# A change to a kernel

A Trainium2 kernel in raw Bass. Each change is traced through the code before it is run; then its result is given, and at the end why.

## The inputs

From the reference program:

~~~python
D_MODEL = 1024
BATCH = 1
SEQ = 128
DEPTH = 1
DEC_BATCH = 1
DEC_SEQ = 512
PAST_LEN = 128
GRID_W = 64
D_MIX = D_MODEL
GLA_HEADS = 4
GLA_WIDTH = D_MIX // 2
GLA_DV = GLA_WIDTH // GLA_HEADS
GLA_DK = GLA_DV // 2
GLA_LOWRANK = 16
GLA_GATE_NORM = 16.0
GLA_CHUNK = 64
SGU_WIDTH = D_MIX - GLA_WIDTH
SGU_GROUPS = 4
SGU_CH = SGU_WIDTH // SGU_GROUPS
SGU_CHUNK = 128
N_EXPERTS = 16
EC_CAPACITY_FACTOR = 2
D_EXPERT = 2048
EPS = 1e-6
QK_W = GLA_HEADS * GLA_DK
OFF_Q = 0
OFF_K = OFF_Q + QK_W
OFF_V = OFF_K + QK_W
OFF_G = OFF_V + GLA_WIDTH
OFF_AF = OFF_G + GLA_WIDTH
OFF_AB = OFF_AF + GLA_LOWRANK
OFF_U = OFF_AB + GLA_LOWRANK
OFF_SV = OFF_U + SGU_WIDTH
D_IN = OFF_SV + SGU_WIDTH
kernel_name = "hybrid_gla_sgu_ecmoe_diffusion_step"
_drawn_inputs = setup_inputs
def setup_inputs(seed: int = 0) -> dict:
    key = jax.random.key(seed)
    ks = jax.random.split(key, 32)
    f32 = jnp.float32
    nrm = lambda i, shape, s: jax.random.normal(ks[i], shape, f32) * s
    st_shape = (DEC_BATCH, DEPTH, GLA_HEADS, GLA_DK, GLA_DV)
    return {
        "x_prompt": nrm(0, (BATCH, SEQ, D_MODEL), 1.0),
        "x_sample": nrm(1, (DEC_BATCH, DEC_SEQ, D_MODEL), 1.0),
        "state_gla_fwd": nrm(2, st_shape, 0.5),
        "state_gla_bwd": nrm(3, st_shape, 0.5),
        "c": nrm(4, (DEC_BATCH, D_MODEL), 1.0),
        "c_ctx": nrm(5, (D_MODEL,), 1.0),
        "ada_w": nrm(6, (DEPTH, D_MODEL, 6 * D_MODEL), 0.5 * D_MODEL ** -0.5),
        "ada_b": nrm(7, (DEPTH, 6 * D_MODEL), 0.02),
        "norm1_w": 1.0 + nrm(8, (DEPTH, D_MODEL), 0.02),
        "w_in": nrm(9, (DEPTH, D_MODEL, D_IN), D_MODEL ** -0.5),
        "gla_wa2_f": nrm(10, (DEPTH, GLA_LOWRANK, QK_W), GLA_LOWRANK ** -0.5),
        "gla_ba_f": nrm(11, (DEPTH, QK_W), 0.1),
        "gla_wa2_b": nrm(12, (DEPTH, GLA_LOWRANK, QK_W), GLA_LOWRANK ** -0.5),
        "gla_ba_b": nrm(13, (DEPTH, QK_W), 0.1),
        "gla_norm_w": 1.0 + nrm(14, (DEPTH, GLA_DV), 0.02),
        "sgu_norm_w": 1.0 + nrm(15, (DEPTH, SGU_WIDTH), 0.02),
        "sgu_ws": nrm(16, (DEPTH, SGU_GROUPS, SGU_CHUNK, SGU_CHUNK), SGU_CHUNK ** -0.5),
        "sgu_bs": 1.0 + nrm(17, (DEPTH, SGU_GROUPS, SGU_CHUNK), 0.02),
        "w_out": nrm(18, (DEPTH, D_MIX, D_MODEL), D_MIX ** -0.5),
        "norm2_w": 1.0 + nrm(19, (DEPTH, D_MODEL), 0.02),
        "router_w": nrm(20, (DEPTH, D_MODEL, N_EXPERTS), D_MODEL ** -0.5),
        "exp_w1": nrm(21, (DEPTH, N_EXPERTS, D_MODEL, D_EXPERT), D_MODEL ** -0.5),
        "exp_w3": nrm(22, (DEPTH, N_EXPERTS, D_MODEL, D_EXPERT), D_MODEL ** -0.5),
        "exp_w2": nrm(23, (DEPTH, N_EXPERTS, D_EXPERT, D_MODEL), D_EXPERT ** -0.5),
        "final_norm_w": 1.0 + nrm(24, (D_MODEL,), 0.02),
    }
def setup_inputs(seed=0):
    import zlib
    import numpy as np
    out = dict(_drawn_inputs(seed))
    spreads = {}
    factors = {'state_gla_fwd': 8.0,
     'state_gla_bwd': 8.0,
     'gla_norm_w': 8.0,
     'sgu_norm_w': 8.0,
     'sgu_bs': 8.0,
     'norm2_w': 8.0,
     'final_norm_w': 2.873}
    for name, (base, spread) in spreads.items():
        noise = np.random.default_rng([zlib.crc32(name.encode()), seed]).standard_normal(out[name].shape)
        drawn = base * np.exp(spread * noise) if base else spread * noise
        out[name] = __import__('jax').numpy.asarray(drawn.astype(out[name].dtype))
    for name, factor in factors.items():
        out[name] = (out[name] * factor).astype(out[name].dtype)
    return out
~~~

## The kernel

This version passes the check below. Parts that the changes do not touch are left out, as marked.

~~~python
from contextlib import ExitStack
import numpy as np
import concourse.bass as bass
from concourse import mybir
ALU = mybir.AluOpType
ACT = mybir.ActivationFunctionType
F32 = mybir.dt.float32
I32 = mybir.dt.int32
U32 = mybir.dt.uint32
AX_X = mybir.AxisListType.X
P = 128
D = 1024
KT = D // P
SAMPLE, PROMPT = 512, 128
TILES = (SAMPLE + PROMPT) // P
ST = SAMPLE // P
TOK = SAMPLE + PROMPT
HEADS, DK, DV = 4, 64, 128
CH = 64
CHUNKS = TOK // CH
SCH = SAMPLE // CH
LOWRANK = 16
GATE_NORM = 16.0
GROUPS = 4
EXPERTS = 16
FE = 2048
CAP_S, CAP_P = 2 * SAMPLE // EXPERTS, 2 * PROMPT // EXPERTS
SLOTS = CAP_S + CAP_P
# ... lines 29 to 31 left out
COL_QK, COL_V, COL_G, COL_A, COL_U, COL_SV = 0, 512, 1024, 1536, 1568, 2080
BANKS = 8
ADA_ORDER = list(range(12))
PAIRS = KT // 2
CHUNK_F = 4096
# ... lines 37 to 43 stand in the diff
    return 4 * (kt // 2) + kt % 2
def shape_constants():
# ... lines 46 to 48 left out
    ident = np.eye(P, dtype=np.float32)
    fwd = (same & (j <= i)).astype(np.float32)
    bwd = (same & (j > i)).astype(np.float32)
    keep = np.broadcast_to((np.arange(TOK) % CH != 0).astype(np.float32), (P, TOK))
    table = np.concatenate([ident, fwd, bwd, keep], axis=1).astype(np.float32)
# ... lines 54 to 58 left out
    token = np.arange(SAMPLE)[None, :]
    row_of = (token // GRID_W == np.arange(SAMPLE // GRID_W)[:, None]).astype(np.float32)
    col_of = (token[:, 0:P] % GRID_W == np.arange(GRID_W)[:, None]).astype(np.float32)
    return table, np.concatenate([emb(SAMPLE // GRID_W), row_of], axis=1), np.concatenate([emb(GRID_W), col_of], axis=1)
FRONT = {("cvec",): 1, ("posC",): 4, ("posR", 0): 5, ("posR", 1): 6, ("posR", 2): 7, ("posR", 3): 0, ("vec",): 1, ("adaF", 0): 1, ("adaG", 0): 6,
         ("xT", 0): 2, ("adaF", 1): 7, ("xT", 1): 3, ("adaG", 1): 6, ("xT", 2): 4, ("xT", 3): 5, ("qkS", 0): 1, ("qkS", 1): 2, ("qkS", 2): 0,
# ... lines 65 to 71 stand in the diff
    names = list(FRONT)
    names += [("qkP",), ("wsT",)]
    names += [("aS",), ("aP",)] + [("zS", h) for h in range(HEADS)] + [("zP",)]
# ... lines 75 to 84 stand in the diff
        if t == 2:
            names += [("mix", ST)]
        names += [("o", t - 1)] + ([("logit", t - 4)] if t >= 4 else []) + [("out", t - 2, 0)]
# ... lines 88 to 101 stand in the diff
    for name in names:
        bank = FRONT.get(name, PLACED.get(name))
# ... lines 104 to 108 left out
JOB, TRUNK_IN_BANK = job_numbers()
# ... lines 110 to 115 left out
PART = 32
# ... lines 117 to 121 left out
TRUNK_CHUNKS = [(ADA[0], 0), (ADA[1], 1), (("in", COL_QK), 2), (ADA[2], "first"), (ADA[3], "second"), (ADA[4], 0), (("in", COL_V), 1),
                (ADA[5], 2), (("in", COL_G), 0), (ADA[6], 1), (ADA[7], 2), (ADA[8], 1), (("in", COL_U), 0), (("in", COL_SV), 2), (ADA[9], 1),
                (("out", 0), 0), (("out", 512), 1), (ADA[10], 2), (ADA[11], 2)]
CHUNK_OF = {c: n for n, (c, slot) in enumerate(TRUNK_CHUNKS)}
# ... lines 126 to 129 left out
    before = [i for i in range(n) if CHUNK_SLOT[i] == slot]
# ... lines 131 to 134 left out
def trunk_kernel(nc, x_prompt, x_sample, s0_f, s0_b, c, c_ctx, ada_w, ada_b, norm1_w, w_in, wa2_f, ba_f,
                 wa2_b, ba_b, gla_norm_w, sgu_norm_w, sgu_ws, sgu_bs, w_out, norm2_w, router_w, w1, w3, w2,
                 final_norm_w, table, pos_row, pos_col, y_prompt, y_sample, new_f, new_b):
    with ExitStack() as ctx:
# ... lines 139 to 144 left out
        ident = consts[:, 0:P]
# ... lines 146 to 149 left out
        vecs = sb("vecs", 96)
        vecs2 = sb("vecs2", 3 * KT)[:].rearrange("p (i k) -> p i k", i=3)
        bias_two = sb("bias_two", EXPERTS)[0:2]
# ... lines 153 to 164 left out
        hT = feat[:].rearrange("p (k n) -> p k n", k=KT)
# ... lines 166 to 176 left out
        att = ring[:, up + 10240:up + 11264].rearrange("p (b h n) -> p b h n", b=2, h=HEADS)
# ... lines 178 to 180 left out
        pos_r = ring[0:SAMPLE // GRID_W, up:up + 1024]
        pos_c = ring[0:GRID_W, up + 1024:up + 1024 + 512 + P]
        both = sb("both", 15872)
# ... lines 184 to 186 left out
        states = both[:, 0:5120].rearrange("p (n h e) -> p n h e", n=CHUNKS, h=HEADS)
        xn = both[:, 0:5120].rearrange("p (t d) -> p t d", t=TILES)
        gate1_rows = both[:, 5120:7168].rearrange("p (w d) -> p w d", w=2)
        kd = both[:, 7680:10240].rearrange("p (t h d) -> p t h d", t=TILES, h=HEADS)
        a_up = both[:, 7680:8192].rearrange("p (h n) -> p h n", h=HEADS)
# ... lines 192 to 194 left out
        ws = both[:, 9216:9728].rearrange("p (g n) -> p g n", g=GROUPS)
        o_tok = both[:, 7680:8704].rearrange("p (b n) -> p b n", b=2)
        o_sq = both[:, 8704:9216]
        o_first = both[:, 7168:7680]
        out_tmp = both[:, 9216:10240].rearrange("p (b n) -> p b n", b=2)
# ... lines 200 to 222 stand in the diff
        xe_rows = both[0:SLOTS, 1536:2560]
        h_rows = both[:, 3584:5120].rearrange("p (r n) -> p r n", r=3)
        h = both[:, 5120:6656].rearrange("p (f n) -> p f n", f=FE // P)
        silu_h = both[:, 6656:7680].rearrange("p (b n) -> p b n", b=2)
        slot_tok = both[:, 7680:7696].bitcast(U32)
        slot_prob = both[:, 7712:7744].rearrange("p (i e) -> p i e", i=2)
        prob_now = both[:, 7744:7746]
        slot_out_p = both[:, 7746:7762].bitcast(U32)
        slot_first_s = both[:, 7762:7778].bitcast(U32)
        slot_first_p = both[:, 7778:7794].bitcast(U32)
        slot_quarter = both[:, 7794:7842].bitcast(U32).rearrange("p (r e) -> p r e", r=PARTS)
# ... lines 234 to 244 left out
        slot_half = both[:, 7842:7858].bitcast(U32)
        y_out = feat[:].rearrange("p (t d) -> p t d", t=TILES)
        y_pair = both[0:2 * PART, 14848:15872].rearrange("p (i n) -> p i n", i=2)
        def o_rows(t):
            return o_first if t == 0 else o_tok[:, t % 2, :]
# ... lines 250 to 255 left out
        def s_vn(t):
            return both[:, 7680 + 512 * t:8192 + 512 * t]
# ... lines 258 to 325 left out
        sguw_loaded = sem("sguw_loaded")
# ... lines 327 to 360 left out
        s_ready = sem("s_ready")
# ... lines 362 to 380 left out
        state_saved = sem("state_saved")
        def bank(n):
            return psum[:, n % BANKS, :]
        def wait_filled(eng, n):
            eng.wait_ge(psum_filled[n % BANKS], n // BANKS + 1)
        def wait_stored(eng, n):
            eng.wait_ge(psum_stored[n % BANKS], n // BANKS + 1)
        def wait_bank_free(pe, n):
            if n >= BANKS:
                wait_stored(pe, n - BANKS)
        def filled(ins, n):
            ins.then_inc(psum_filled[n % BANKS], 1)
        def stored(ins, n):
            ins.then_inc(psum_stored[n % BANKS], 1)
# ... lines 395 to 408 left out
        def wait_trunk_chunk(pe, n):
            slot = CHUNK_SLOT[n]
            if slot in EXTRA:
                pe.wait_ge(extra_loaded[slot], 16)
                return extra[slot].rearrange("p (k n) -> p k n", k=KT)
            pe.wait_ge(slot_loaded[slot], 16 * loads_up_to(n))
            return chunk(slot).rearrange("p (k n) -> p k n", k=KT)
# ... lines 416 to 419 left out
        def wait_trunk_chunk_read(sp, n):
            name, col = TRUNK_CHUNKS[n][0]
            if name == "ada" and col == 0:
                wait_filled(sp, JOB["adaF", 1])
            elif name == "ada" and col // 512 in SUMMED:
                sp.wait_ge(ada_step, 2 * KT * (col // 512 - 3))
            elif name == "ada" and col // 512 >= 10:
                sp.wait_ge(gate2_step, 2 * KT * (col // 512 - 9))
            elif name == "ada":
# ... lines 429 to 435 stand in the diff
        def wait_expert_chunk_read(sp, m, expert):
# ... lines 437 to 449 left out
        in_k = w_in[0].rearrange("(k p) n -> p k n", p=P)
# ... lines 451 to 457 stand in the diff
        def _(sp):
# ... lines 459 to 462 left out
            qk_slot = chunk(CHUNK_SLOT[CHUNK_OF["in", COL_QK]]).rearrange("p (k n) -> p k n", k=KT)
# ... lines 464 to 477 left out
            def load_expert_chunk(m, expert):
                slot = EXPERT_SLOT[m % RING]
                if m < 8:
                    which, k2 = EXPERT_CHUNKS[m]
                    src = (w1, w3)[which][0, bass.ds(expert, 1)].rearrange("a (p k) n -> p (a k) n", p=P)[:, 2 * k2:2 * k2 + 2, :]
                    dst = chunk(slot).rearrange("p (k n) -> p k n", k=2)
                else:
                    src = w2[0, bass.ds(expert, 1)].rearrange("a (p k) n -> p (a k) n", p=P)[:, (m - 8) * 4:(m - 8) * 4 + 4, :]
                    dst = chunk(slot).rearrange("p (k n) -> p k n", k=4)
                sp.dma_start(dst, src).then_inc(slot_loaded[slot], 16)
            for n, ((name, col), slot) in enumerate(TRUNK_CHUNKS):
# ... lines 489 to 492 left out
                src = {"ada": ada_k, "in": in_k, "out": out_k}[name][:, :, col:col + 512]
                sp.dma_start(chunk(slot).rearrange("p (k n) -> p k n", k=KT), src).then_inc(slot_loaded[slot], 16)
                if n == 5:
                    sp.dma_start(consts[:, P:], table[:, P:3 * P + TOK]).then_inc(consts_loaded, 16)
# ... lines 497 to 503 left out
                if n == 14:
                    sp.wait_ge(fin_ready, 1)
                    sp.dma_start(new_f[0, 0].rearrange("h d e -> d h e"), fin[0:DK, :, :]).then_inc(state_saved, 16)
                    sp.dma_start(new_b[0, 0].rearrange("h d e -> d h e"), fin[DK:P, :, :]).then_inc(state_saved, 16)
# ... lines 508 to 535 left out
            sp.wait_ge(state_saved, 32)
            sp.wait_ge(last_saved, 32)
        @block.gpsimd
        def _(pool):
# ... lines 540 to 544 left out
            for gr in range(4):
                lo = gr * PART
                pool.dma_start(a_up[lo:lo + LOWRANK, :, 0:DK], wa2_f[0].rearrange("r (h n) -> r h n", n=DK)).then_inc(wa_loaded, 16)
                pool.dma_start(a_up[lo + LOWRANK:lo + 2 * LOWRANK, :, DK:P], wa2_b[0].rearrange("r (h n) -> r h n", n=DK))\
                    .then_inc(wa_loaded, 16)
            pool.dma_start(w_a, in_k[:, :, COL_A:COL_A + 2 * LOWRANK]).then_inc(wa_loaded, 16)
# ... lines 551 to 557 stand in the diff
                pool.dma_start(gate1_sums[0:1, w, :], ada_b[:, 128 * GATE1:128 * GATE1 + D]).then_inc(gate1_bias_loaded, 16)
            wait_filled(pool, JOB["adaR", 3])
            nc.gpsimd.memset(att, 0.0).then_inc(pool_zeroed, 1)
            pool.wait_ge(ident_loaded, 16)
            nc.gpsimd.tensor_scalar(twice_diag, ident, 1.0, None, ALU.add).then_inc(twice_diag_ready, 1)
            pool.wait_ge(twice_diag_ready, 1)
            def double_diagonal(t):
                wait_stored(pool, JOB["attF", t])
                wait_stored(pool, JOB["attB", t])
                nc.gpsimd.tensor_tensor(att[:, t % 2, :, :], att[:, t % 2, :, :], twice_diag[:, None, :].to_broadcast([P, HEADS, P]), ALU.mult)\
# ... lines 568 to 585 left out
            for t in range(2):
                double_diagonal(t)
# ... lines 588 to 594 stand in the diff
                save_rows(t)
# ... lines 596 to 599 left out
            cols = [slice(half * 512, (half + 1) * 512) for half in range(2)]
            def prompt_gate(half):
                wait_stored(pool, JOB["out", ST, half])
                nc.gpsimd.tensor_tensor(out_tmp[:, half, :], out_tmp[:, half, :], gate1_rows[:, 1, cols[half]], ALU.mult).then_inc(residual_step, 1)
            prompt_gate(0)
            pool.wait_ge(residual_step, 1)
            nc.gpsimd.tensor_tensor(x[:, ST, cols[0]], x[:, ST, cols[0]], out_tmp[:, 0, :], ALU.add).then_inc(residual_step, 1)
            pool.wait_ge(xn2_saved, 16 * ST)
            wait_stored(pool, JOB["slotsS",])
            pool.indirect_dma_start(out=xe_rows[0:CAP_S, :], out_offset=None, in_=xn2_dram[0:SAMPLE, :],
                                    in_offset=bass.IndirectOffsetOnAxis(ap=slot_first_s[0:CAP_S, 0:1], axis=0)).then_inc(gathered, 16)
            prompt_gate(1)
            pool.wait_ge(residual_step, 3)
            nc.gpsimd.tensor_tensor(x[:, ST, cols[1]], x[:, ST, cols[1]], out_tmp[:, 1, :], ALU.add).then_inc(x1_ready, 1)
            save_rows(ST)
            pool.dma_start(final_w, final_norm_w.rearrange("(a n) -> a n", a=1).to_broadcast([P, D])).then_inc(final_loaded, 16)
# ... lines 616 to 652 left out
        def _(pe):
            def ada_product(c5, steps=range(2)):
                if c5 < PAIRS:
                    pe.wait_ge(ada_shift_loaded[c5], 16)
                w = wait_trunk_chunk(pe, CHUNK_OF["ada", 512 * c5])
# ... lines 658 to 666 left out
            def ada_first_product(half):
                pe.wait_ge(ada_first_loaded, 32)
                if half == 1:
                    pe.wait_ge(ada_second_loaded, 16)
                    wait_trunk_chunk(pe, CHUNK_OF["ada", 0])
# ... lines 672 to 704 left out
            def project(name, col, tiles=range(TILES)):
                w = wait_trunk_chunk(pe, CHUNK_OF["in", col])
                for t in tiles:
                    n = JOB[name, t]
                    wait_bank_free(pe, n)
                    for kt in range(KT):
                        mm = nc.tensor.matmul(bank(n), hT[:, kt, t * P:(t + 1) * P], w[:, kt, :],
                                              start=(kt == 0), stop=(kt == KT - 1))
                    filled(mm, n)
# ... lines 714 to 777 left out
            wait_trunk_chunk(pe, CHUNK_OF["in", COL_QK])
# ... lines 779 to 846 left out
            def gate2_products():
                pe.wait_ge(gate2_step, 4 * KT)
                n = JOB["g2",]
                wait_bank_free(pe, n)
                for half in range(2):
                    for w in range(2):
                        at = PART * (2 * half + w)
                        mm = nc.tensor.matmul(bank(n)[at:at + PART, :], ones.to_broadcast([P, PART]), gate2_sums(half, w), start=True, stop=True)
                filled(mm, n)
            def attention(t):
# ... lines 857 to 859 left out
                for hd in range(HEADS):
                    for d, n in enumerate(jobs):
                        mm = nc.tensor.matmul(bank(n)[:, hd * P:(hd + 1) * P], k[d * DK:(d + 1) * DK, hd, t * P:(t + 1) * P],
                                              q[d * DK:(d + 1) * DK, hd, t * P:(t + 1) * P], start=True, stop=True)
                        if hd == HEADS - 1:
                            filled(mm, n)
            def gla_out(t):
# ... lines 867 to 869 left out
                for hd in range(HEADS):
# ... lines 871 to 873 left out
                for hd in range(HEADS):
# ... lines 875 to 879 left out
                filled(mm, n)
            def mix_channels(t):
                n = JOB["mix", t]
# ... lines 883 to 890 stand in the diff
                n = JOB["g1",]
                wait_bank_free(pe, n)
                for w in range(2):
                    for half in range(2):
                        at = PART * (2 * w + half)
# ... lines 896 to 905 stand in the diff
            attention(1)
            wait_stored(pe, JOB["wsT",])
            project("sv", COL_SV, [0])
            sum_rows(9)
            project("sv", COL_SV, [1])
# ... lines 911 to 913 left out
            for t in range(2, TILES):
                project("sv", COL_SV, [t])
                mix_channels(t - 1)
            def spare_products(name, at, count):
                wait_bank_free(pe, JOB[(name,) + at])
                for i in range(count):
# ... lines 920 to 941 stand in the diff
            def by_row(rows):
                return rows.rearrange("p (m k) -> p k m", k=KT)
            def route_turn(t):
                pe.wait_ge(x1_ready, t + 1)
                for half in range(2):
                    n = JOB["hT", t, half]
                    wait_bank_free(pe, n)
                    for j in range(4):
                        kt = 4 * half + j
                        mm = nc.tensor.transpose(bank(n)[:, j * P:(j + 1) * P], by_row(x[:, t, :])[:, kt, :], ident)
                    filled(mm, n)
            def route_parts(t):
                n = JOB["lgT", t]
                wait_bank_free(pe, n)
                wait_stored(pe, JOB["hT", t, 0])
                wait_stored(pe, JOB["hT", t, 1])
                for i in range(2):
                    for gr in range(4):
                        kt = 4 * i + gr
                        mm = nc.tensor.matmul(bank(n)[gr * PART:(gr + 1) * PART, 0:P], router_amp[:, kt].rearrange("p w e -> p (w e)"), h2T[:, kt, :],
                                              start=(i == 0), stop=(i == 1))
                filled(mm, n)
            def route_sum(t):
# ... lines 965 to 967 left out
                wait_stored(pe, JOB["lgT", t])
# ... lines 969 to 975 left out
            def route_bias():
                wait_stored(pe, JOB["bias_two",])
# ... lines 978 to 987 left out
            for t in range(2, TILES + 1):
# ... lines 989 to 995 left out
                mix_out(t - 2, 0)
# ... lines 997 to 1002 left out
                mix_out(t - 2, 1)
# ... lines 1004 to 1006 left out
                if t >= 3:
                    route_parts(t - 3)
            route_turn(ST - 1)
            route_sum(ST - 2)
            spare_products("hT", (ST, 0), 1)
            route_parts(ST - 1)
            route_sum(ST - 1)
            mix_turn(ST)
            spare_products("hT", (ST, 0), 1)
            pe.wait_ge(probs_ready, 1)
            n = JOB["pS",]
            wait_bank_free(pe, n)
            for t in range(2):
                three = probs[:, t:t + 3, :].rearrange("p t e -> p (t e)")
                mm = nc.tensor.transpose(bank(n)[0:PART + EXPERTS, t * P:(t + 1) * P], three, ident)
            filled(mm, n)
            def sample_slots():
                pe.wait_ge(top_rows_ready, 1)
                n = JOB["slotsS",]
                wait_bank_free(pe, n)
                filled(nc.tensor.transpose(bank(n)[:, 0:EXPERTS], top_rows[:, 0, :], ident[0:EXPERTS, 0:EXPERTS]), n)
            gate2_products()
            mix_out(ST, 0)
            mix_out(ST, 1, (4, sample_slots))
            spare_products("lgT", (ST,), 3)
            pe.wait_ge(gathered, 16)
            for half in range(2):
                n = JOB["XS", half]
                wait_bank_free(pe, n)
                for j in range(4):
                    kt = 4 * half + j
                    mm = nc.tensor.transpose(bank(n)[:, j * CAP_S:(j + 1) * CAP_S], by_row(xe_rows[0:CAP_S, :])[:, kt, :],
                                             ident[0:CAP_S, 0:CAP_S])
                filled(mm, n)
# ... lines 1041 to 1043 left out
            def prompt_probs():
# ... lines 1045 to 1047 left out
                filled(nc.tensor.transpose(bank(n)[0:EXPERTS, 0:P], probs[:, ST, 0:EXPERTS], ident), n)
            def all_slots():
# ... lines 1050 to 1052 left out
                for i in range(9):
                    mm = nc.tensor.transpose(bank(n)[:, i * EXPERTS:(i + 1) * EXPERTS], top_rows[:, i, :], ident[0:EXPERTS, 0:EXPERTS])
# ... lines 1055 to 1063 left out
            def expert_products(expert, first=False, last=False):
# ... lines 1065 to 1098 left out
                if first:
                    behind = {(0, 0, 0): [lambda: route_parts(ST)], (0, 0, 1): [lambda: route_sum(ST)], (0, 1, 0): [prompt_probs],
# ... lines 1101 to 1160 left out
        def _(act):
# ... lines 1162 to 1166 left out
            act.dma_start(ident, table[:, 0:P]).then_inc(ident_loaded, 16)
            for row, src in vec_sources:
                act.dma_start(vec_rows[row:row + src.shape[0], 0:src.shape[1]], src).then_inc(c_loaded if row < C_ROWS else vecs_loaded, 16)
            act.dma_start(vec_rows[V_BA:V_BA + HEADS, DK:P], ba_b.rearrange("a (h n) -> (a h) n", n=DK)).then_inc(vecs_loaded, 16)
# ... lines 1171 to 1226 left out
            for m in range(5):
                n = JOB["qkS", m] if m < 4 else JOB["qkP",]
                wait_filled(act, n)
                for mm in ([m] if m < 4 else range(4)):
                    dst, scale = (q, DK ** -0.5) if mm < 2 else (k, 1.0)
                    for hh in range(2):
                        for half in range(2):
                            src = bank(n)[hh * DK:(hh + 1) * DK, :] if m < 4 else bank(n)[hh * DK:(hh + 1) * DK, mm * P:(mm + 1) * P]
# ... lines 1235 to 1263 left out
            for t in range(TILES):
                n = JOB["kd", t]
                wait_filled(act, n)
                stored(nc.scalar.copy(kd[:, t, :, :], bank(n).rearrange("p (h n) -> p h n", h=HEADS)), n)
            act.wait_ge(qe_ready, 1)
            act.wait_ge(ke_ready, 1)
            for ck in range(CHUNKS):
                n = JOB["ds", ck]
                wait_filled(act, n)
                src = bank(n).rearrange("p (h e) -> p h e", h=HEADS)
# ... lines 1274 to 1278 left out
                else:
                    dsts = [(slice(0, DK), fin[0:DK, :, :]), (slice(DK, P), states[DK:P, SCH, :, :])]
# ... lines 1281 to 1291 stand in the diff
                        for half in range(2):
                            at = PART * (2 * w + half)
# ... lines 1294 to 1312 stand in the diff
            def scale_rows(t):
                act.wait_ge(x1_recip, t + 1)
                nc.scalar.activation(x1_scale[:, t:t + 1], stats[:, 97:98], ACT.Sqrt).then_inc(x1_rs, 1)
                act.wait_ge(x1_rs, t + 1)
                nc.scalar.activation(xn2[:, t, :], x[:, t, :], ACT.Copy, scale=x1_scale[:, t:t + 1]).then_inc(xn2_ready, 1)
            def o_store(t):
# ... lines 1319 to 1325 stand in the diff
            def h2_store(t):
                n = JOB["hT", t, 0]
                wait_filled(act, n)
                if t > 0:
                    wait_filled(act, JOB["lgT", t - 1])
                stored(nc.scalar.copy(h2T[:, 0:4, :], bank(n).rearrange("p (k n) -> p k n", k=4)), n)
            for t in range(TILES):
                n = JOB["sv", t]
                wait_filled(act, n)
                stored(nc.scalar.activation(s_vn(t), bank(n), ACT.Gelu_apprx_tanh), n)
# ... lines 1336 to 1354 left out
            mix_store(ST)
            nc.scalar.activation(stats[:, 126:127], x1_scale[:, 0:1], ACT.Sqrt)
# ... lines 1357 to 1362 stand in the diff
                    nc.scalar.copy(gate2_s[PART * to:PART * (to + 1)], bank(n)[own])
                own = slice((2 * half + 1) * PART, (2 * half + 2) * PART)
                for to in (half, half + 2):
                    ins = nc.scalar.copy(gate2_p[PART * to:PART * (to + 1)], bank(n)[own])
            stored(ins, n)
            for half in range(2):
                n = JOB["out", ST, half]
                wait_filled(act, n)
                stored(nc.scalar.copy(out_tmp[:, half, :], bank(n)), n)
# ... lines 1372 to 1380 left out
            for j in range(4):
                kt = 4 + j
                ins = nc.scalar.activation(xe[:, kt, 0:CAP_S], bank(n)[:, j * CAP_S:(j + 1) * CAP_S], ACT.Identity,
# ... lines 1384 to 1412 left out
        def _(dve):
# ... lines 1414 to 1443 left out
            def sum_ada(c5):
# ... lines 1445 to 1452 left out
                if c5 in (8, 9):
                    wait_filled(dve, JOB["sum", 6 if c5 == 8 else 8])
# ... lines 1455 to 1601 left out
            def mask(t):
                for name, m in (("attF", mask_f), ("attB", mask_b)):
# ... lines 1604 to 1609 left out
                    stored(nc.vector.copy_predicated(att[:, t % 2, :, :], m[:, None, :].to_broadcast([P, HEADS, P]),
                                                     bank(n).rearrange("p (h n) -> p h n", h=HEADS)), n)
            def head_norm(t):
                ot, squares = o_rows(t), keep[:, 0:512] if t == 0 else o_sq
                wait_stored(dve, JOB["o", t])
                link(nc.vector.tensor_tensor(squares, ot, ot, ALU.mult))
                link(nc.vector.tensor_reduce(stats[:, 104:108], squares.rearrange("p (g n) -> p g n", g=HEADS), AX_X, ALU.add))
                mean_recip(stats[:, 104:108], stats[:, 104:108], DV, o_recip)
                dve.wait_ge(o_rs, t + 1)
                o3 = ot.rearrange("p (g n) -> p g n", g=HEADS)
                link(nc.vector.tensor_tensor(o3, o3, stats[:, 108:112, None].to_broadcast([P, HEADS, P]), ALU.mult))
# ... lines 1621 to 1624 left out
            mask(1)
# ... lines 1626 to 1638 stand in the diff
                                                    vecs2[:, 0, :, None].to_broadcast([P, KT, 2]), ALU.add, ALU.mult))
                dve.wait_ge(router_loaded, 16)
                for w in range(2):
                    ins = nc.vector.tensor_tensor(router_amp[:, :, w, :], router, amp2[:, :, w:w + 1].to_broadcast([P, KT, EXPERTS]), ALU.mult)
                ins.then_inc(router_amp_ready, 1)
            dve.wait_ge(sguw_loaded, 16)
            for t in range(TILES):
                wait_stored(dve, JOB["sv", t])
                sv = s_vn(t)
                link(nc.vector.tensor_tensor(sgu_sq, sv, sv, ALU.mult))
                link(nc.vector.tensor_reduce(stats[:, 80:84], sgu_sq.rearrange("p (g n) -> p g n", g=GROUPS), AX_X, ALU.add))
                mean_recip(stats[:, 80:84], stats[:, 80:84], P, sgu_recip)
                dve.wait_ge(sgu_rs, t + 1)
                sv3 = sv.rearrange("p (g n) -> p g n", g=GROUPS)
                nc.vector.tensor_tensor(sv3, sv3, stats[:, 84:88, None].to_broadcast([P, GROUPS, P]), ALU.mult)\
# ... lines 1654 to 1656 left out
                if t == 1:
# ... lines 1658 to 1661 left out
                    nc.vector.tensor_reduce(group_sum, ident.rearrange("p (g c) -> p c g", g=4), AX_X, ALU.add).then_inc(group_sum_ready, 1)
                    nc.vector.tensor_tensor(fold.rearrange("p (a n) -> p a n", a=2), ident[:, None, 0:CAP_S].to_broadcast([P, 2, CAP_S]),
                                            ident[:, None, CAP_S:P].to_broadcast([P, 2, CAP_S]), ALU.add).then_inc(fold_ready, 1)
            def residual(t, half):
                w = 0 if t < ST else 1
                n = JOB["out", t, half]
                cols = slice(half * 512, (half + 1) * 512)
# ... lines 1669 to 1678 left out
            def store_route(t):
                n = JOB["hT", t, 1]
                wait_filled(dve, n)
                if t > 0:
                    wait_filled(dve, JOB["lgT", t - 1])
                stored(nc.vector.tensor_copy(h2T[:, 4:8, :], bank(n).rearrange("p (k n) -> p k n", k=4)), n)
            def store_logit_parts(t):
                n = JOB["lgT", t]
                wait_filled(dve, n)
                if t > 0:
                    wait_filled(dve, JOB["logit", t - 1])
# ... lines 1690 to 1710 left out
            n = JOB["bias_two",]
            wait_filled(dve, n)
            stored(nc.vector.tensor_copy(bias_two, bank(n)[0:2, 0:EXPERTS]), n)
            for t in range(2, TILES + 1):
# ... lines 1715 to 1719 left out
                if t == 2:
                    mix_store(ST)
                    wait_stored(dve, JOB["g1",])
                    n = JOB["bias",]
                    wait_filled(dve, n)
# ... lines 1725 to 1731 stand in the diff
                    link(ins)
                sum_gate2(*((0, 0, 2), (0, 4, 6), (1, 0, 2), (1, 4, 8))[t - 2])
# ... lines 1734 to 1743 left out
            def softmax(lo, hi):
# ... lines 1745 to 1748 left out
                nc.vector.tensor_tensor(part, part, top[:, :, None].to_broadcast([P, n, EXPERTS]), ALU.subtract).then_inc(max_ready, 1)
# ... lines 1750 to 1779 left out
            wait_stored(dve, JOB["logit", ST - 1])
# ... lines 1781 to 1788 left out
            nc.vector.copy_predicated(top_rows[:, 0, 0:CAP_S], half_mask.bitcast(I32), first_at).then_inc(top_rows_ready, 1)
# ... lines 1790 to 1793 left out
            nc.vector.tensor_tensor(top_rows[:, 1, 0:CAP_S], own_val, half_val, ALU.max).then_inc(slots_ready, 1)
            nc.vector.tensor_tensor(top_rows[:, 1, CAP_S:P], own_val, half_val, ALU.max)
            xe_parts = ((slice(0, CAP_S), 0), (slice(CAP_S, SLOTS), 1))
            def modulate(src, half, own, parts=xe_parts):
                kt = slice(4 * half, 4 * half + 4)
                first, end = parts[0][0].start, parts[-1][0].stop
                src = src[:, 0:4 * (end - first)].rearrange("p (k n) -> p k n", k=4)
# ... lines 1801 to 1819 left out
            wait_stored(dve, JOB["logit", ST])
# ... lines 1821 to 1845 left out
            nc.vector.tensor_copy(top_rows[:, 2, PADDED:PADDED + CAP_P], top_val[0:EXPERTS, CAP_S:SLOTS]).then_inc(top_rows_ready, 1)
# ... lines 1847 to 1857 left out
            src = bank(n)[:, 0:KT * CAP_P].rearrange("p (k n) -> p k n", k=KT)
# ... lines 1859 to 1895 left out
            def expert_work(expert, last=False):
# ... lines 1897 to 1938 left out
                for half in range(2):
                    rows, cols = slice(PART * half, PART * (half + 1)), slice(512 * half, 512 * (half + 1))
# ... lines 1941 to 1948 left out
                for half in range(2):
                    rows, cols = slice(CAP_S * half, CAP_S * (half + 1)), slice(512 * half, 512 * (half + 1))
# ... lines 1951 to 1979 left out
~~~

## The check

Each version is built for the chip and then run in the instruction-level simulator with its race detector on. The run must end, and the outputs must be finite and agree with the reference within bounds. A version can fail by a data race, a semaphore race, a deadlock, NaN or inf, wrong values, a read of memory that it has not written, or a refusal by the build. The simulator fills memory that was never written with NaN and refuses most reads of bytes that still belong to an earlier tile.

## Change 1, to the kernel above

~~~diff
--- before.py
+++ after.py
@@ -37,7 +37,7 @@
 RING = 6
 TRUNK_RING = 3
 ZERO_PRODUCTS = 2
-V_C, V_CCTX, V_ADAB, V_N1, V_BS, V_BA, V_GLAW, V_ROWS = 0, 8, 16, 64, 72, 76, 80, 81
+V_C, V_CCTX, V_ADAB, V_N1, V_SGUW, V_BA, V_GLAW, V_ROWS = 0, 8, 16, 64, 72, 76, 80, 81
 C_ROWS = V_ADAB
 GATE1, SHIFT2, SCALE2, GATE2 = 16, 24, 32, 40
 def shift1(kt):
@@ -65,7 +65,7 @@
          ("qkS", 3): 3, ("adaR", 1): 6, ("adaT", 1): 7, ("xT", 4): 4, ("xT", 5): 5, ("adaR", 2): 6, ("adaT", 2): 7, ("xTp", 0): 6,
          ("xTp", 1): 7, ("xT", 6): 4, ("xT", 7): 5, ("adaR", 3): 6, ("adaT", 3): 7}
 SUMMED = range(4, 10)
-PLACED = {("mT", ST, 0): 7, ("mT", ST, 1): 3, ("pS",): 2, ("out", ST, 0): 0, ("out", ST, 1): 1,
+PLACED = {("mT", ST): 7, ("pS",): 2, ("out", ST, 0): 0, ("out", ST, 1): 1,
           ("slotsS",): 7, ("g2",): 6, ("hT", ST, 0): 5, ("hT", ST, 1): 4, ("lgT", ST): 7, ("XS", 0): 2, ("XS", 1): 6, ("logit", ST): 5,
           ("pP",): 5, ("slots",): 5, ("XP",): 6}
 def job_numbers():
@@ -75,10 +75,10 @@
     names += [("v", t) for t in range(TILES)]
     names += [("g", t) for t in range(TILES)] + [("sum", 6)]
     names += [("kd", 0), ("kd", 1), ("sum", 7)] + [("kd", t) for t in range(2, TILES)] + [("ds", n) for n in range(CHUNKS)]
-    names += [("u", 0), ("sum", 8)] + [("g1",)] + [("u", t) for t in range(1, TILES)]
+    names += [("uS", 0), ("sum", 8)] + [("g1",)] + [("uS", gr) for gr in range(1, GROUPS)] + [("uP",)]
     names += [(name, t) for t in range(2) for name in ("attF", "attB")]
     names += [("sv", 0), ("sum", 9), ("sv", 1), ("mix", 0), ("o", 0)] + [(name, t - i) for t in range(2, TILES) for i, name in enumerate(("sv", "mix"))]
-    names += [("bias_two",), ("mT", 0, 0), ("mT", 0, 1)]
+    names += [("bias_two",), ("mT", 0)]
     for t in range(2, TILES + 1):
         if t < TILES:
             names += [("attF", t), ("attB", t)]
@@ -88,14 +88,14 @@
         if t == 2:
             names += [("bias",)]
         if t < TILES:
-            names += [("mT", t - 1, 0), ("mT", t - 1, 1)]
+            names += [("mT", t - 1)]
         if t >= 3:
             names += [("hT", t - 3, 0), ("hT", t - 3, 1)]
         names += [("out", t - 2, 1)]
         if t >= 3:
             names += [("lgT", t - 3)]
     names += [("hT", ST - 1, 0), ("hT", ST - 1, 1), ("logit", ST - 2), ("lgT", ST - 1), ("logit", ST - 1)]
-    names += [("mT", ST, 0), ("mT", ST, 1), ("pS",), ("g2",), ("out", ST, 0), ("slotsS",), ("out", ST, 1)]
+    names += [("mT", ST), ("pS",), ("g2",), ("out", ST, 0), ("slotsS",), ("out", ST, 1)]
     names += [("XS", 0), ("XS", 1), ("hT", ST, 0), ("hT", ST, 1), ("lgT", ST), ("logit", ST)]
     names += [("pP",), ("slots",), ("XP",)]
     numbers, in_bank, turn = {}, [0] * BANKS, 4
@@ -200,23 +200,23 @@
         s = both[:, 10240:12800].rearrange("p (t n) -> p t n", t=TILES)
         gate1_sums = both[:, 10752:12800].rearrange("p (w d) -> p w d", w=2)
         ada_sums = both[:, 12800:14848].rearrange("p (b w n) -> p b w n", b=2, w=2)
-        mixT = both[:, 12800:14848].rearrange("p (b k n) -> p b k n", b=2, k=KT)
+        mixT = both[:, 12800:13824].rearrange("p (b k n) -> p b k n", b=2, k=HEADS)
         sgu_sq = both[:, 13824:14336]
         fin = both[:, 14336:14848].rearrange("p (h e) -> p h e", h=HEADS)
         ada_rows = both[:, 12800:13824].rearrange("p (b n) -> p b n", b=2)
         h2T = both[:, 14848:15872].rearrange("p (k n) -> p k n", k=KT)
         zeros = both[:, 14848:15360]
         wsT = both[:, 14848:15360].rearrange("p (g n) -> p g n", g=GROUPS)
-        sgu_w = both[:, 15360:15872]
+        sgu_b = both[:, 15360:15872]
         half_rows = slice(PART, PART + EXPERTS)
-        top_work = both[0:PART + EXPERTS, 10240:10496]
-        top_work_p = both[0:EXPERTS, 10496:10624]
-        top_at = both[0:PART + EXPERTS, 10880:10976].bitcast(U32)
-        top_val = both[0:PART + EXPERTS, 10976:11072]
-        half_val, half_at, first_at, half_mask = (both[0:EXPERTS, 10624 + CAP_S * i:10624 + CAP_S * (i + 1)] for i in range(4))
-        top_rows = both[0:EXPERTS, 11072:12224].rearrange("p (i n) -> p i n", i=9)
-        quarter_at = both[0:EXPERTS, 12224:12228].rearrange("p (a n) -> p a n", a=4)
-        assert 12228 <= 10240 + 512 * ST
+        top_rows = both[0:EXPERTS, 10240:11392].rearrange("p (i n) -> p i n", i=9)
+        quarter_at = both[0:EXPERTS, 11392:11396].rearrange("p (a n) -> p a n", a=4)
+        top_at = both[0:PART + EXPERTS, 11400:11496].bitcast(U32)
+        top_val = both[0:PART + EXPERTS, 11496:11592]
+        half_val, half_at, first_at, half_mask = (both[0:EXPERTS, 11592 + CAP_S * i:11592 + CAP_S * (i + 1)] for i in range(4))
+        top_work = both[0:PART + EXPERTS, 11848:12104]
+        top_work_p = both[0:EXPERTS, 12104:12232]
+        assert 11592 <= 10240 + 512 * (ST - 1) and 12232 <= 10240 + 512 * ST
         xe = both[:, 0:768].rearrange("p (k n) -> p k n", k=KT)
         xq = both[:, 768:1536].rearrange("p (r n) -> p r n", r=PARTS)
         xe_rows_p = both[0:CAP_P, 2560:3584]
@@ -429,7 +429,7 @@
                 wait_filled(sp, JOB["adaR", col // 512])
             elif name == "in":
                 last = {COL_QK: ("qkP",), COL_V: ("v", TILES - 1), COL_G: ("g", TILES - 1),
-                        COL_U: ("u", TILES - 1), COL_SV: ("sv", TILES - 1)}[col]
+                        COL_U: ("uP",), COL_SV: ("sv", TILES - 1)}[col]
                 wait_filled(sp, JOB[last])
             else:
                 wait_filled(sp, JOB["out", TILES - 1, col // 512])
@@ -451,7 +451,7 @@
         out_k = w_out[0].rearrange("(k p) n -> p k n", p=P)
         vec_sources = [(V_C, c.rearrange("a (k n) -> (a k) n", n=P)), (V_CCTX, c_ctx.rearrange("(k n) -> k n", n=P)),
                        (V_ADAB, ada_b.rearrange("a (k n) -> (a k) n", n=P)), (V_N1, norm1_w.rearrange("a (k n) -> (a k) n", n=P)),
-                       (V_BS, sgu_bs[0]), (V_GLAW, gla_norm_w),
+                       (V_SGUW, sgu_norm_w.rearrange("a (g n) -> (a g) n", n=P)), (V_GLAW, gla_norm_w),
                        (V_BA, ba_f.rearrange("a (h n) -> (a h) n", n=DK))]
         block = ctx.enter_context(nc.Block())
         @block.sync
@@ -551,7 +551,7 @@
             pool.dma_start(router, router_w[0].rearrange("(p k) e -> p k e", k=KT)).then_inc(router_loaded, 16)
             for i, src in enumerate((norm2_w[0], ada_b[0, 128 * SHIFT2:128 * SHIFT2 + D], ada_b[0, 128 * SCALE2:128 * SCALE2 + D])):
                 pool.dma_start(vecs2[:, i, :], src.rearrange("(p k) -> p k", k=KT)).then_inc(vecs2_loaded, 16)
-            pool.dma_start(sgu_w, sgu_norm_w.to_broadcast([P, 512])).then_inc(sguw_loaded, 16)
+            pool.dma_start(sgu_b, sgu_bs.rearrange("a g n -> a (g n)").to_broadcast([P, 512])).then_inc(sguw_loaded, 16)
             nc.gpsimd.memset(gate1_sums, 0.0).then_inc(gate1_zeroed, 1)
             pool.wait_ge(gate1_zeroed, 1)
             for w in range(2):
@@ -588,7 +588,7 @@
             pool.wait_ge(o_ready, 1)
             wait_filled(pool, JOB["sv", TILES - 1])
             clear_gate2(0)
-            wait_filled(pool, JOB["mT", 0, 0])
+            wait_filled(pool, JOB["mT", 0])
             clear_gate2(1)
             double_diagonal(2)
             for t in range(ST):
@@ -883,8 +883,8 @@
                 pe.wait_ge(sgu_vn_ready, t + 1)
                 wait_bank_free(pe, n)
                 for gr in range(GROUPS):
-                    mm = nc.tensor.matmul(bank(n)[:, gr * P:(gr + 1) * P], wsT[:, gr, :],
-                                          s_vn(t)[:, gr * P:(gr + 1) * P], start=True, stop=True)
+                    mm = nc.tensor.matmul(bank(n)[:, gr * P:(gr + 1) * P], s_vn(t)[:, gr * P:(gr + 1) * P],
+                                          wsT[:, gr, :], start=True, stop=True)
                 filled(mm, n)
             def gate1_products():
                 pe.wait_ge(ada_step, 4 * KT)
@@ -896,10 +896,28 @@
                         mm = nc.tensor.matmul(bank(n)[at:at + PART, :], ones.to_broadcast([P, PART]), gate1_sums[:, w, half * 512:(half + 1) * 512],
                                               start=True, stop=True)
                 filled(mm, n)
-            project("u", COL_U, [0])
+            def gate_channels(gr):
+                w = wait_trunk_chunk(pe, CHUNK_OF["in", COL_U])
+                n = JOB["uS", gr]
+                wait_bank_free(pe, n)
+                for kt in range(KT):
+                    mm = nc.tensor.matmul(bank(n), w[:, kt, gr * P:(gr + 1) * P], hT[:, kt, 0:SAMPLE], start=(kt == 0), stop=(kt == KT - 1))
+                filled(mm, n)
+            def gate_channels_prompt():
+                w = wait_trunk_chunk(pe, CHUNK_OF["in", COL_U])
+                n = JOB["uP",]
+                wait_bank_free(pe, n)
+                for gr in range(GROUPS):
+                    for kt in range(KT):
+                        mm = nc.tensor.matmul(bank(n)[:, gr * P:(gr + 1) * P], w[:, kt, gr * P:(gr + 1) * P], hT[:, kt, SAMPLE:TOK],
+                                              start=(kt == 0), stop=(kt == KT - 1))
+                filled(mm, n)
+            gate_channels(0)
             sum_rows(8)
             gate1_products()
-            project("u", COL_U, range(1, TILES))
+            for gr in range(1, GROUPS):
+                gate_channels(gr)
+            gate_channels_prompt()
             pe.wait_ge(qe_ready, 1)
             pe.wait_ge(ke_ready, 1)
             attention(0)
@@ -920,22 +938,20 @@
                     nc.tensor.matmul(bank(JOB[(name,) + at])[:, 0:3 * P], ident, consts[:, 0:3 * P], start=True, stop=True)
             def mix_turn(t):
                 pe.wait_ge(o_ready, t + 1)
+                n = JOB["mT", t]
+                wait_bank_free(pe, n)
+                for j in range(HEADS):
+                    mm = nc.tensor.transpose(bank(n)[:, j * P:(j + 1) * P], o_rows(t)[:, j * P:(j + 1) * P], ident)
+                filled(mm, n)
+            def mix_out(t, half, behind=None):
+                wait_stored(pe, JOB["mT", t])
                 pe.wait_ge(s_ready, t + 1)
-                for half in range(2):
-                    n = JOB["mT", t, half]
-                    wait_bank_free(pe, n)
-                    src = o_rows(t) if half == 0 else s[:, t, :]
-                    for j in range(4):
-                        mm = nc.tensor.transpose(bank(n)[:, j * P:(j + 1) * P], src[:, j * P:(j + 1) * P], ident)
-                    filled(mm, n)
-            def mix_out(t, half, behind=None):
-                wait_stored(pe, JOB["mT", t, 0])
-                wait_stored(pe, JOB["mT", t, 1])
                 w = wait_trunk_chunk(pe, CHUNK_OF["out", 512 * half])
                 n = JOB["out", t, half]
                 wait_bank_free(pe, n)
                 for kt in range(KT):
-                    mm = nc.tensor.matmul(bank(n), mixT[:, t % 2, kt, :], w[:, kt, :], start=(kt == 0), stop=(kt == KT - 1))
+                    mix = mixT[:, t % 2, kt, :] if kt < HEADS else s[:, t, (kt - HEADS) * P:(kt - HEADS + 1) * P]
+                    mm = nc.tensor.matmul(bank(n), mix, w[:, kt, :], start=(kt == 0), stop=(kt == KT - 1))
                     if behind is not None and kt == behind[0]:
                         behind[1]()
                 filled(mm, n)
@@ -1281,11 +1297,13 @@
                 for rows, dst in dsts:
                     ins = nc.scalar.copy(dst, src[rows])
                 stored(ins, n)
-            for t in range(TILES):
-                n = JOB["u", t]
+            wait_filled(act, JOB["g1",])
+            for gr in range(GROUPS):
+                n = JOB["uS", gr]
                 wait_filled(act, n)
-                stored(nc.scalar.activation(s[:, t, :], bank(n), ACT.Gelu_apprx_tanh), n)
-                if t == 0:
+                stored(nc.scalar.activation(s[:, 0:ST, gr * P:(gr + 1) * P], bank(n).rearrange("p (t n) -> p t n", t=ST),
+                                            ACT.Gelu_apprx_tanh), n)
+                if gr == 0:
                     n = JOB["g1",]
                     wait_filled(act, n)
                     for w in range(2):
@@ -1294,19 +1312,16 @@
                             for to in range(0, P, PART):
                                 ins = nc.scalar.copy(gate1_rows[to:to + PART, w, half * 512:(half + 1) * 512], bank(n)[at:at + PART])
                     stored(ins, n)
+            n = JOB["uP",]
+            wait_filled(act, n)
+            stored(nc.scalar.activation(s[:, ST, :], bank(n), ACT.Gelu_apprx_tanh), n)
             def mix_store(t):
-                n = JOB["mT", t, 0]
+                n = JOB["mT", t]
                 wait_filled(act, n)
-                if t == 1:
-                    act.wait_ge(state_saved, 32)
-                    act.wait_ge(s_ready, TILES)
                 if t >= 2:
                     wait_filled(act, JOB["out", t - 2, 1])
-                stored(nc.scalar.activation(mixT[:, t % 2, 0:4, :], bank(n).rearrange("p (k n) -> p k n", k=4), ACT.Identity,
+                stored(nc.scalar.activation(mixT[:, t % 2, :, :], bank(n).rearrange("p (k n) -> p k n", k=4), ACT.Identity,
                                             bias=0.0, scale=vecs[:, V_GLAW:V_GLAW + 1]), n)
-                n = JOB["mT", t, 1]
-                wait_filled(act, n)
-                stored(nc.scalar.copy(mixT[:, t % 2, 4:8, :], bank(n).rearrange("p (k n) -> p k n", k=4)), n)
             def square(t):
                 act.wait_ge(x1_ready, t + 1)
                 nc.scalar.activation(xn2[:, t, :], x[:, t, :], ACT.Square, accum_out=stats[:, 96:97]).then_inc(x1_squared, 1)
@@ -1319,7 +1334,7 @@
                 n = JOB["o", t]
                 wait_filled(act, n)
                 if t >= 3:
-                    wait_filled(act, JOB["mT", t - 2, 0])
+                    wait_filled(act, JOB["mT", t - 2])
                 stored(nc.scalar.copy(o_rows(t), bank(n)), n)
                 act.wait_ge(o_recip, t + 1)
                 nc.scalar.activation(stats[:, 108:112], stats[:, 104:108], ACT.Sqrt).then_inc(o_rs, 1)
@@ -1357,6 +1372,7 @@
             n = JOB["g2",]
             wait_filled(act, n)
             wait_filled(act, JOB["out", ST - 1, 1])
+            act.wait_ge(state_saved, 32)
             for half in range(2):
                 own = slice(2 * half * PART, (2 * half + 1) * PART)
                 for to in (2 * half, 2 * half + 1):
@@ -1626,13 +1642,13 @@
             def mix_store(t):
                 n = JOB["mix", t]
                 wait_filled(dve, n)
-                stored(nc.vector.tensor_tensor(sgu_sq, bank(n), sgu_w, ALU.mult), n)
-                wait_stored(dve, n)
                 for gr in range(GROUPS):
                     cols = slice(gr * P, (gr + 1) * P)
-                    ins = nc.vector.scalar_tensor_tensor(s[:, t, cols], sgu_sq[:, cols], vecs[:, V_BS + gr:V_BS + gr + 1],
-                                                         s[:, t, cols], ALU.add, ALU.mult)
-                ins.then_inc(s_ready, 1)
+                    ins = nc.vector.scalar_tensor_tensor(sgu_sq[:, cols], bank(n)[:, cols], vecs[:, V_SGUW + gr:V_SGUW + gr + 1],
+                                                         sgu_b[:, cols], ALU.mult, ALU.add)
+                stored(ins, n)
+                wait_stored(dve, n)
+                nc.vector.tensor_tensor(s[:, t, :], s[:, t, :], sgu_sq, ALU.mult).then_inc(s_ready, 1)
                 dve.wait_ge(s_ready, t + 1)
             def second_amps():
                 link(nc.vector.scalar_tensor_tensor(amp2, mod[:, SCALE2:SCALE2 + KT, :], 1.0,
@@ -1725,7 +1741,7 @@
                     stored(nc.vector.tensor_copy(bias_rows, bank(n)[:, 0:2 * EXPERTS].rearrange("p (w e) -> p w e", w=2)), n)
                     wait_stored(dve, n)
                 if t == TILES:
-                    wait_filled(dve, JOB["mT", ST - 1, 1])
+                    wait_filled(dve, JOB["out", ST - 2, 1])
                     nc.vector.memset(top_rows, 0.0)
                     for a in range(4):
                         ins = nc.vector.memset(quarter_at[:, a, :], float(a))
~~~

### Trace

1. Hunks in order.
 - Rows 72-75 of the vectors become `V_SGUW` instead of `V_BS`.
 - `PLACED` loses `("mT", ST, 1): 3` and keeps one `("mT", ST): 7`.
 - The job list: five `u` jobs become `uS` 0-3 and `uP`; each pair of `mT` jobs becomes one.
 - `mixT` shrinks to 12800:13824; `sgu_w` becomes `sgu_b`; the `top_*` scratch is rearranged over `s` tiles 0 to 3.
 - SP waits on `("uP",)`; the DMA sources for the norm weight and bias swap places.
 - Pool waits on the new `mT` name.
 - PE: `mix_channels` swaps its operands, `gate_channels` replaces `project("u")`, `mix_turn` makes four transposes, and `mix_out` reads `s` directly.
 - ACT: a `g1` wait comes first, the stores are channel-major, `mix_store` has one half, and `state_saved` moves to the `g2` store.
 - DVE: `mix_store` is rewritten, and the `top_rows` wait becomes `("out", ST - 2, 1)`.

2. Layout of the gate. `uS` gives [channel, 512 tokens] per group, and the store puts it in `s[:, 0:ST, gr * P:(gr + 1) * P]`, so `s[:, t, gr*128 + n]` holds token n of tile t. `uP` gives the same form for tile 4. The swapped matmul computes `s_vn.T @ wsT`, that is [channel, token], in the same form. The weight is now per partition (`V_SGUW + gr`) and the bias varies along the free axis (`sgu_b`). Then `mix_out` uses `s[:, t, ...]` as an already transposed stationary operand for `kt` 4-7. The values agree.

3. Does the first gate store overwrite live `gate1_sums` (10752:12800)? `s[:, 0:ST]` spans 10240:12288, so group 0 now reaches it. The added `wait_filled(act, JOB["g1",])` comes before that store, and `g1` follows the matmuls that read the sums. On PE, `g1` does not need `uS` 0 stored: the bank of `uS` 0 is next used eight rotation jobs later. Neither a race nor a cycle arises here.

4. Removed ACT waits. `state_saved` and `s_ready` at t == 1 guarded `mixT`'s second buffer, formerly 13824:14848, over `sgu_sq` and `fin`. That buffer is now 13312:13824, ending where `sgu_sq` starts. The shrink disposes of both reasons. Where `gate2_s` lies is left out.

5. DVE `mix_store`. One PSUM input, one SBUF tensor and a pointer scalar go to SBUF. `stored(ins, n)` then `wait_stored(dve, n)` orders the multiply after all four group writes only through the last one's completion, on a strict FIFO engine, and `dve.wait_ge(s_ready, t + 1)` orders the next overwrite of `sgu_sq`. `mix_out` waits for `s_ready` at t + 1 before reading `s`. Sound.

6. Scratch over `s`. `top_rows` and `quarter_at` end at 11396, inside `s` tiles 0-2. The memset waits for `out(2,1)` filled, the last reader of tile 2; matmuls finish in program order, which the Trainium skill states. The parts reaching into tile 3 are used around lines left out after `wait_stored(dve, JOB["logit", ST - 1])`, which PE issues after `out(3,1)`. No fault is visible.

7. Bank rotation. Removing one `mT` per tile for tiles 0-3 shifts later jobs by up to four banks, while `PLACED` jobs stay fixed. The allocation starts from `turn = 4`; jobs without a `FRONT` or `PLACED` bank take the next bank in rotation (the lines after that are left out, so this is tested in step 8). Run by hand:
 - `qkP` 4, `wsT` 5, `aS` 6, `aP` 7, `zS` 0-3, `zP` 4, `v` 5,6,7,0,1, `g` 2-6, `sum6` 7.
 - `kd0` 0, `kd1` 1, `sum7` 2, `kd` 3,4,5, ten `ds` 6 through 7, `uS0` 0, `sum8` 1, `g1` 2, `uS` 3,4,5, `uP` 6.
 - `att` 7,0,1,2, `sv0` 3, `sum9` 4, `sv1` 5, `mix0` 6, `o0` 7, then `sv`/`mix` 0-5, `bias_two` 6, `mT0` 7.
 - t=2: `attF` 0, `attB` 1, `mix4` 2, `o1` 3, `out00` 4, `bias` 5, `mT1` 6, `out01` 7.
 - t=3: 0, 1, `o2` 2, `out10` 3, `mT2` 4, `hT0` 5,6, `out11` 7, `lgT0` 0.
 - t=4: 1, 2, `o3` 3, `logit0` 4, `out20` 5, `mT3` 6, `hT1` 7,0, `out21` 1, `lgT1` 2.
 - t=5: `o4` 3, `logit1` 4, `out30` 5, `hT2` 6,7, `out31` 0, `lgT2` 1.
 - Tail: `hT3` 2,3, `logit2` 4, `lgT3` 5, `logit3` 6, then `mT4` placed in 7.

8. Test of the rotation on the old list. Four more jobs put `hT2` in 2,3, `out31` in 4, `lgT2` in 5, `hT3` in 6,7, `logit2` in 0, `lgT3` in 1 and `logit3` in 2. The old fixed places `mT` 7 and 3, then `hT(ST)` 5 and 4, fall on banks that such a rotation leaves free early. The rule fits the passing kernel.

9. Who holds bank 5 when `hT(ST,0)` is anticipated? PE runs `route_turn(ST - 1)`, `route_sum(ST - 2)`, `spare_products("hT", (ST, 0), 1)`, `route_parts(ST - 1)`. The spare begins with `wait_bank_free(pe, JOB[(name,) + at])`, which waits for the preceding job in bank 5 to be stored. Formerly that was `lgT2`, issued at t = 5 and storable. Now it is `lgT3`, which only the next PE call, `route_parts(ST - 1)`, fills. DVE's `store_logit_parts(3)` waits for `lgT3` filled. PE waits for the store, the store waits for PE, and no other line stores that job.

10. Of the remaining fixed jobs, `mT4` in 7 follows `hT21`, `pS` in 2 follows `hT30`, `g2` in 6 follows `logit3`, and `out4` in 0 and 1 follow `out31` and `lgT2`. All of these predecessors come earlier on PE; only the first spare product is misplaced.

11. Weighing: the data layout, overlaps and removed waits hold up on the printed lines. The bank shift makes PE wait for a job it has not issued, on every schedule. The allocator's body is partly left out, but the rotation fits the old placements. A deadlock near the last sample route is forecast.

Verdict before the run: it deadlocks (chance of passing: 10 in 100).

### Result

The version deadlocked.

~~~text
DeadlockException: Deadlock detected!
simulate(): machine quiescent with 12 timeline(s) still parked — deadlock:
  Core 0: DVE waits for PE, PE waits for ACT, ACT waits for DVE.
  The program has branches, so an instruction said to be still to come may never run.
  Core 0: DVE is stuck at I-3878 (EventSemaphore, just before kernel.py:1706): psum_filled5 (Sem105) is 16 and must be >= 17. PE I-1599 (Matmult, kernel.py:977) would add 1, but comes 9 instructions after I-1588, where PE is stuck; 7 more instructions would add to it.
  Core 0: PE is stuck at I-1588 (Matmult, kernel.py:938): psum_stored5 (Sem113) is 16 and must be >= 17. ACT I-3016 (TensorCopy, kernel.py:1346) would add 1, but comes 18 instructions after I-2992, where ACT is stuck; 7 more instructions would add to it.
  Core 0: ACT is stuck at I-2992 (Activation, kernel.py:1369): max_ready (Sem243) is 0 and must be >= 1. DVE I-3886 (TensorTensor, kernel.py:1765) would add 1, but comes 5 instructions after I-3878, where DVE is stuck; 1 more instruction would add to it.
  Core 0: PL is stuck at I-330 (TensorTensor, kernel.py:603): psum_stored0 (Sem108) is 14 and must be >= 15. ACT I-3009 (TensorCopy, kernel.py:13
~~~

## Trying a fix

Step 9 found it: PE at 938 needs psum_stored5 at 17, `lgT3`'s store; DVE needs psum_filled5 at 17, which `route_parts` at 977 gives later. The repair must point the first spare at a bank already stored: `("mT", ST)`, bank 7, last held by `hT21`.

~~~diff
--- before.py
+++ after.py
@@ -1025,5 +1025,5 @@
             route_turn(ST - 1)
             route_sum(ST - 2)
-            spare_products("hT", (ST, 0), 1)
+            spare_products("mT", (ST,), 1)
             route_parts(ST - 1)
             route_sum(ST - 1)
~~~

`route_parts(2)` already waited for `hT21` to be stored, so the spare's wait is met without later PE work. `mix_turn(ST)` then overwrites all 512 columns of bank 7 on the same engine, before `mT4` is reported filled. The second `hT` spare follows `route_sum(ST - 1)`, which waits for `lgT3`. The remaining risk is a race or wrong value past the old stop, chiefly from the moved `state_saved` wait and the rearranged scratch, whose neighbours are partly left out. Chance of passing: 85 in 100.

The patched version passed the check.

The run confirms that aiming the first spare product at `("mT", ST)` removes the deadlock and that the values agree; the patched version was not run on a chip. It cures the fault and gives up nothing of the change: layout, job list and spare count stay.

"The repair must point the first spare at a bank already stored" is too strong: that call placed behind `route_sum(ST - 1)` would wait for a job already stored (not run).

## Why change 1 failed

A spare product takes no job number of its own. `wait_bank_free(pe, JOB[(name,) + at])` waits for the job eight numbers earlier in the named job's bank, so that predecessor's fill has to stand before the spare on PE. The rule comes from the code.

Before the change the predecessor in bank 5 was `lgT2`, filled in the last turn of the loop.

A chip would hang too: the hang page of the Trainium skill lists unsatisfiable semaphore waits as a cause.

The trace in hindsight. The forecast was right; step 9 decided it.

The recounts hold: `mixT`'s second buffer is 13312:13824, `quarter_at` ends at 11396, and in the old list four more jobs put `lgT2` in bank 5.

Steps 7 and 8 rested on the allocator's left-out lines. The message agrees with the run by hand, which settles that doubt for bank 5. Step 9 took the storing of `lgT3` from a partly left-out `store_logit_parts`; the DVE wait fits it. The message names an ACT copy at 1346 for the wait of PE, and by line count that is the copy in `h2_store`, which stores `hT` jobs and not `lgT3`. ACT itself waits for `max_ready`, which DVE gives behind its stuck wait, so the wait of PE and the wait of DVE already close the cycle.

Steps 4 and 6 left the place of `gate2_s` and the tile 3 scratch uses open. The first run stopped too early to settle them; the patched version passed with both as the change has them, so no fault showed there, though the left-out lines remain unread.

To carry over. When a change adds or removes jobs in a rotating PSUM bank list, recount the predecessor of each fixed-bank job, and check that anything waiting early for that bank stands after the fill of the predecessor on the same engine, and that the store of the predecessor needs nothing that this engine issues later.
